# A change to a kernel

A Trainium2 kernel in raw Bass. Each change is traced through the code before it is run; then its result is given, and at the end why.

## The inputs

From the reference program:

~~~python
D_MODEL = 1024
BATCH = 1
SEQ = 256
DEPTH = 2
MEM_LEN = 256
EPS = 1e-6
RW_HEAD = 64
RW_HEADS = D_MODEL // RW_HEAD
RW_DECAY_LORA = 64
RW_AAA_LORA = 64
RW_MV_LORA = 32
RW_GN_EPS = 64e-5
GDN_HEAD = 128
GDN_HEADS = D_MODEL // GDN_HEAD
GDN_CONV = 4
GDN_CHUNK = 64
MLA_HEADS = 8
MLA_HEAD = D_MODEL // MLA_HEADS
MLA_Q_RANK = 256
MLA_KV_RANK = 256
IDX_HEADS = 8
IDX_HEAD = 64
TOPK_MAX = 256
Q_BLOCK = 128
XA_HEADS = 4
XA_HEAD = D_MODEL // XA_HEADS
D_FF = 2816
N_EXPERTS = 8
TOP_K = 2
D_FF_EXPERT = 3584
N_DENSE = (DEPTH + 1) // 2
N_MOE = DEPTH // 2
A_SPLITS = (D_MODEL, D_MODEL, D_MODEL, RW_DECAY_LORA, RW_AAA_LORA)
B_SPLITS = (3 * D_MODEL, GDN_HEADS, GDN_HEADS)
C_SPLITS = (MLA_Q_RANK, MLA_KV_RANK, IDX_HEAD, IDX_HEADS)
A_IN = sum(A_SPLITS)
B_IN = sum(B_SPLITS)
C_IN = sum(C_SPLITS)
G_IN = 3 * D_MODEL
D_IN = A_IN + B_IN + C_IN + G_IN
kernel_name = 'hybrid_rwkv7_gdn_dsa_moe_block'
~~~

The reference program's inputs, by name, type and shape:

~~~text
x: float32 [1, 256, 1024]
mem: float32 [1, 256, 1024]
norm_mix: float32 [2, 1024]
w_in: float32 [2, 1024, 9944]
rw_mu: float32 [2, 3200]
rw_w0: float32 [2, 1024]
rw_w2: float32 [2, 64, 1024]
rw_a0: float32 [2, 1024]
rw_a2: float32 [2, 64, 1024]
rw_k_k: float32 [2, 1024]
rw_k_a: float32 [2, 1024]
rw_r_k: float32 [2, 16, 64]
rw_gn_g: float32 [2, 1024]
rw_gn_b: float32 [2, 1024]
rw_v0: float32 [1, 1024]
rw_v1: float32 [1, 1024, 32]
rw_v2: float32 [1, 32, 1024]
gdn_conv: float32 [2, 4, 3072]
gdn_A_log: float32 [2, 8]
gdn_dt_bias: float32 [2, 8]
gdn_norm_g: float32 [2, 128]
mla_q_norm: float32 [2, 256]
mla_w_uq: float32 [2, 256, 1024]
mla_kv_norm: float32 [2, 256]
mla_w_uk: float32 [2, 256, 8, 128]
mla_w_uv: float32 [2, 256, 8, 128]
idx_w_q: float32 [2, 256, 512]
idx_k_g: float32 [2, 64]
idx_k_b: float32 [2, 64]
w_mix_out: float32 [2, 1024, 1024]
mem_norm: float32 [1024]
norm_xattn: float32 [2, 1024]
xa_w_q: float32 [2, 1024, 1024]
xa_w_kv: float32 [2, 1024, 2048]
xa_w_o: float32 [2, 1024, 1024]
norm_ffn: float32 [2, 1024]
ffn_w_gate: float32 [1, 1024, 2816]
ffn_w_up: float32 [1, 1024, 2816]
ffn_w_down: float32 [1, 2816, 1024]
moe_router: float32 [1, 1024, 8]
moe_w_gate: float32 [1, 8, 1024, 3584]
moe_w_up: float32 [1, 8, 1024, 3584]
moe_w_down: float32 [1, 8, 3584, 1024]
final_norm: float32 [1024]
~~~

## The kernel

This version passes the check below. Parts that the changes do not touch are left out, as marked.

~~~python
import itertools
import math
from contextlib import ExitStack
import numpy as np
import concourse.bass as bass
from concourse import mybir
F32 = mybir.dt.float32
ALU = mybir.AluOpType
ACT = mybir.ActivationFunctionType
AX = mybir.AxisListType
P = 128
D = 1024
T = 256
LAYERS = 2
KT = D // P
TT = T // P
EPS = 1e-6
RW_N = 64
RW_CHUNKS = T // RW_N
RW_PAIRS = D // P
GN_EPS = 64e-5
GH = D // P
TOPK = 64
FF = 2816
FE = 3584
NE = 8
A_IN, B_IN = 3 * D + 128, 3 * D + 16
C0 = A_IN + B_IN
G0 = C0 + 256 + 256 + 64 + 8
DECAY = math.exp(-0.5)
# ... lines 31 to 37 stand in the diff
PASSES = ((0, 0), (0, 1), (1, 0))
FILL, TAKEN = -3.0e38, -3.39e38
PARAMS = [("norm_mix", 8), ("mu", 25), ("w0", 8), ("a0", 8), ("k_k", 8), ("k_a", 8), ("r_k", 8),
          ("gn_g", 8), ("gn_b", 8), ("v0", 8), ("norm_xattn", 8), ("norm_ffn", 8), ("q_norm", 2),
# ... lines 42 to 48 left out
CONSTS = [("ident", 128), ("ones", 128), ("blk", 128), ("maskbd", 128), ("antibd", 128),
          ("maskGA", 128), ("maskGB", 128), ("gdnmask", 256), ("level", 64 * LEVELS), ("eye2", 64),
          ("fill", 512), ("cumask", 512), ("slot", T)]
# ... lines 52 to 55 left out
def make_consts():
# ... lines 57 to 61 left out
    c = {
        "ident": s == t, "ones": np.ones((P, P)), "blk": same, "maskbd": same, "antibd": ~same,
# ... lines 64 to 69 left out
    c["slot"] = np.arange(T)[None, :] + 1 + 0 * s
    c["cumask"] = (np.arange(2 * T)[None, :] % RW_N != 0) & (i[:, None] >= 0)
    q = i[:, None]
# ... lines 73 to 87 stand in the diff
        "mo_gat mo_GA mo_gtr mo_GT mo_y mo_sc mo_x").split()
class Counter:
    def __init__(self, sems):
# ... lines 91 to 93 left out
    def inc(self, name):
        self.sent[name] = self.sent.get(name, 0) + 1
        self.latest = name
        return self.sems[name], 1
    def last(self):
        return self.sems[self.latest], self._at(self.latest, self.sent[self.latest])
    def need(self, name, k=1, spare=0, view=None):
        n = self.seen[name, view] = self.seen.get((name, view), 0) + k
        return self._at(name, n - spare) if n > spare else None
    def skip(self, name, k, view=None):
        self.seen[name, view] = self.seen.get((name, view), 0) + k
# ... lines 105 to 113 left out
def build(nc, x, mem, consts, params, w_in, w2, a2, v1, v2, w_uq, w_uk, w_uv, w_qI, w_mix, xa_q, xa_kv, xa_o,
          ff_g, ff_u, ff_d, router, me_g, me_u, me_d, final_norm, v_first, out):
    ctx = ExitStack()
    with ctx:
        def sb(name, shape):
            return ctx.enter_context(nc.sbuf_tensor(name, shape, F32))
        S = {n: ctx.enter_context(nc.semaphore(n)) for n in SEMS}
# ... lines 121 to 130 stand in the diff
        rtmp = sb("rtmp", [P, 64])
        small = sb("small", [P, 80])
        yacc = sb("yacc", [P, KT, T])
        MIXF = 28608
        NORM_AT = 16384
        arena = sb("arena", [P, MIXF])
        at = 0
        def view(buf, start, *shape):
            v = buf[:, start:start + math.prod(shape)]
            names = "abcd"[:len(shape)]
            if len(shape) > 1:
                v = v.rearrange(f"p ({' '.join(names)}) -> p {' '.join(names)}", **dict(zip(names, shape)))
            return v
        def area(*shape):
            nonlocal at
            v = view(arena, at, *shape)
            at += math.prod(shape)
            assert at <= MIXF
            return v
        yflat = yacc[:, :, :].rearrange("p a b -> p (a b)")
        xn = view(arena, NORM_AT, TT, D)
# ... lines 152 to 157 left out
        tmp = area(16, T)
# ... lines 159 to 217 left out
        mt = area(6, T)
# ... lines 219 to 227 left out
        def parts(*shape):
            a = area(math.prod(shape)).bitcast(mybir.dt.bfloat16)
            return [view(a, i * math.prod(shape), *shape) for i in range(2)]
        w_parts = [parts(FFN_SLOT) for _ in range(FFN_BUFS)]
        pair_parts = [view(arena, b * FFN_SLOT, 2 * FFN_SLOT).bitcast(mybir.dt.bfloat16).rearrange("p (a h n) -> p a h n", a=2, h=2)
                      for b in range(0, FFN_BUFS, 2)]
# ... lines 234 to 238 left out
        at = NORM_AT + TT * D + D
        xtok = view(area(2 * D).bitcast(BF16), 0, 2, TT, D)
        pick = view(area(TT * T).bitcast(BF16), 0, 2, TT, T)
        ident_b = area(P // 2).bitcast(BF16)
        gpick, GT = area(TT, T), area(TT, T)
        xg = view(area(2 * KT * T).bitcast(BF16), 0, 2, 2, KT, T)
        sil = view(yflat, 0, 4, 2, T)
        yT = view(arena, NORM_AT, KT, T)
# ... lines 247 to 252 stand in the diff
        def pc(l, name, j=0):
            return par[:, l, PCOL[name] + j:PCOL[name] + j + 1]
        def b4(ap, n=4):
            return ap.unsqueeze(1).to_broadcast([ap.shape[0], n, ap.shape[1]])
        def bk(i, lo=0, w=512):
            return bank[i][:, lo:lo + w]
        def bk4(i):
            return bank[i][:, :].rearrange("p (a b) -> p a b", a=4)
        def slot_ap(s):
            return ring[:, s * SLOT:(s + 1) * SLOT]
# ... lines 263 to 356 left out
        def ffn_chunks(g, u, d, n):
            for f in range(0, n, 256):
# ... lines 359 to 361 left out
                yield [(0, (w // P, D), rows(d[f:f + w]), 0, P)]
# ... lines 363 to 367 left out
        def down_chunks(n, e):
            f = n % STEPS * FE_STEP
            for h in range(2):
                yield view_of((2, D)), rows(me_d[0, e, f + 256 * h:f + 256 * h + 256])
        def used(n, phase):
# ... lines 373 to 378 stand in the diff
            return used(n, (1, 1, 3, 3, 4, 5)[i])
        SIDE = {(1, 0): ("y", 0), (1, 1): ("y", 1), (1, 2): ("y", 2), (2, 0): ("y", 3), (2, 1): ("w", 0),
                (2, 2): ("s", 0), (3, 0): ("s", 1), (3, 1): ("s", 2), (3, 2): ("s", 3)}
        SIDE.update({(4 + i // 3, i % 3): ("g", i) for i in range(8)})
        def side_round(n, point):
            e, f = n // STEPS, n % STEPS
            kind, r = SIDE.get((f, point), (None, 0))
            if kind == "g":
                return (kind, e + 1, r) if e < NE - 1 else (None, 0, 0)
            if kind is not None and e:
# ... lines 389 to 395 stand in the diff
            def next(self, slots):
                s = self.pos % slots
                self.pos += 1
                need = self.last.get(s, -1) + 1
                self.last[s] = self.n
                self.n += 1
                return s, need
# ... lines 403 to 409 stand in the diff
        WITH_VRES, WITH_TANH = (4, 1), 3
        EARLY = 6
        WITH_FRONT, WITH_RECUR, WITH_BOTH, WITH_INVERT = (2, 3, 2, 2, 3, 3, 3, 1, 1, 1), (2, 2, 2, 2, 2, 2, 1, 1), 1, (1, 1)
# ... lines 413 to 440 left out
        def _(sp):
            sp.dma_start(par[:, :, :], params.rearrange("l p n -> p l n")).then_inc(S["par_dma"], 16)
            sp.dma_start(xt[:, :, :], x.rearrange("(a p) d -> p a d", p=P)).then_inc(S["in_dma"], 16)
            sp.dma_start(cs[:, :], consts).then_inc(S["par_dma"], 16)
            def load(chunk, slots, rounds=0):
                s, need = sp_s.next(slots)
                if need:
                    sp.wait_ge(S["weights_used"], rounds + need)
                landed[s] += 16 * sum(1 + (src.shape[-1] < shape[1]) for _, shape, src, _, _ in chunk)
                mix_due.append(landed[s])
                for col, shape, src, p0, np_ in chunk:
                    dst = slot_ap(s)[p0:p0 + np_, col:col + math.prod(shape)].rearrange("p (k n) -> p k n", k=shape[0])
                    sp.dma_start(dst[:, :, 0:src.shape[-1]], src).then_inc(S[f"slot{s}"], 16)
                    if src.shape[-1] < shape[1]:
                        sp.dma_start(dst[:, :, src.shape[-1]:], src).then_inc(S[f"slot{s}"], 16)
# ... lines 456 to 464 stand in the diff
                    sp.wait_ge(S["x_new"], 12 * l + 4)
                nff[0] += 1
                landed[b] += 16
                ffn_due.append(landed[b])
                return b
            for l in range(LAYERS):
                sp_s.phase()
                if l:
                    sp.wait_ge(S["w_lo"], nff[0])
                for i, ch in enumerate(mix_chunks(l)):
                    if not l and i == 2:
                        sp.dma_start(yacc[:, :, :].rearrange("p a b -> p (a b)").rearrange("p (a d) -> p a d", a=TT),
                                     mem.rearrange("(a p) d -> p a d", p=P)).then_inc(S["mem_dma"], 16)
                    if not l and i == MIX_SLOTS:
                        sp.dma_start(rout[:, :, :], rows(router)).then_inc(S["rout_dma"], 16)
                    if i == MIX_SLOTS:
                        if l:
                            sp.wait_ge(S["x_new"], 12)
                            sp.wait_ge(S["mem_dma"], 32)
                            sp.dma_start(vfirst, v_first.rearrange("p (a b) -> p a b", a=KT)).then_inc(S["mem_dma"], 16)
                        sp.dma_start(wl[0:64, :], w2[l]).then_inc(S["wl_dma"], 16)
                        sp.dma_start(wl[64:128, :], a2[l]).then_inc(S["wl_dma"], 16)
                    load(ch, MIX_SLOTS)
                base = nff[0]
                if l == 0:
                    for ch in ffn_chunks(ff_g[0], ff_u[0], ff_d[0], FF):
                        b = ring_free(0, base)
                        for _, shape, src, _, _ in ch:
                            sp.dma_start(view(ring, b * FFN_SLOT, *shape), src).then_inc(S[f"slot{b}"], 16)
            def load_moe(chunks):
                for dst, src in chunks:
                    b = ring_free(1, base)
                    sp.dma_start(dst(b), src).then_inc(S[f"slot{b}"], 16)
            for n in range(NE * STEPS):
# ... lines 499 to 505 stand in the diff
            load_moe(down_chunks(NE * STEPS - 1, NE - 1))
            for t in range(TT):
                sp.wait_ge(S["norm_x0"], 1 + 3 * LAYERS + t + 1)
                if t:
                    sp.wait_ge(S["norm_xn"], 1 + 3 * LAYERS + 1)
                sp.dma_start(out[t * P:(t + 1) * P, :], yflat[:, t * D:(t + 1) * D]).then_inc(S["in_dma"], 16)
            sp.wait_ge(S["in_dma"], 48)
        @block.tensor
        def _(pe):
            c = Counter(S)
            owed = [0]
            mix_seen = iter(mix_due)
            mm, tr_ = nc.tensor.matmul, nc.tensor.transpose
            def tr(o, i_):
                return tr_(o, i_, C("ident")[0:i_.shape[0], 0:i_.shape[0]])
            held = [False]
            def release(i):
                if owed[0] and not held[0]:
                    i.then_inc(S["weights_used"], owed[0])
                    owed[0] = 0
            def chunk(slots):
                s, _ = pe_s.next(slots)
                pe.wait_ge(S[f"slot{s}"], next(mix_seen))
# ... lines 529 to 710 left out
            def gdn_beside(l):
                slots = side_slots(l)
                slot = lambda: next(slots)
# ... lines 714 to 727 left out
            def front_rw(cp):
# ... lines 729 to 759 left out
                mm(bk(0), C("blk"), tw(5), start=True, stop=True).then_inc(S["rw_sums"], 1)
# ... lines 761 to 775 left out
            def rwkv(l):
# ... lines 777 to 814 left out
                pe.wait_ge(S["wl_dma"], 32 * (l + 1))
# ... lines 816 to 829 left out
                filled(recur_rw(1), None, side, 2)
                for i in range(4):
                    mm(bk(GN_BANK[i]), C("blk"), branch[:, 2 * i:2 * i + 2, :], start=True, stop=True).then_inc(S["gn_m"], 1)
# ... lines 833 to 839 stand in the diff
                unread(5, 1)
                pe.wait_ge(S["gn_y"], c.need("gn_y"))
            def recur_rw(g):
# ... lines 843 to 886 left out
            def front_gd(heads, bufs):
                gt, kq, dec, (b_bc, b_ss, b_kk, b_tr) = bufs
                for h in heads:
# ... lines 890 to 893 left out
                    mm(bk(b_ss), C("ones"), gt[:, 0:2, :], start=True, stop=True).then_inc(S["gd_ss"], 1)
# ... lines 895 to 1038 left out
            def mla(l, keys):
                pe.wait_ge(S["ml_sq"], c.need("ml_sq"))
                for i in range(4):
                    m = mm(bk(2, 256 * (i // 2), T), C("ones"), mt[:, i, :], start=i % 2 == 0, stop=i % 2 == 1)
                    if i == 3:
                        m.then_inc(S["ml_ss"], 1)
                    if i == 0:
                        release(m)
# ... lines 1047 to 1053 stand in the diff
                pe.wait_ge(S["ml_n"], c.need("ml_n"))
                for src in (cqk[:, 0:2], cqk[:, 2:4]):
                    w = chunk(MIX_SLOTS)
                    proj(w.rearrange("p (k n) -> p k n", k=2), 8, src, 2)
                    owed[0] += 1
                w = chunk(MIX_SLOTS)
                proj_tok(w.rearrange("p (k n) -> p k n", k=2), cqk[:, 2:4], 2, 4)
                owed[0] += 1
                w = chunk(MIX_SLOTS)
                proj(w[:, 0:1024].rearrange("p (k n) -> p k n", k=2), 4, cqk[:, 0:2], 2)
                owed[0] += 1
                pe.wait_ge(S["kI_n"], c.need("kI_n"))
                pe.wait_ge(S["proj_evac"], c.need("proj_evac", 0))
                for n in range(TT * 8):
                    qt, h = n // 8, n % 8
                    r = 64 * (h % 2)
                    due = c.need("ix_rl", 1, spare=4)
                    if due is not None:
                        pe.wait_ge(S["ix_rl"], due)
                    mm(bk(2 + h % 4, 0, 256), qI[r:r + 64, h // 2, qt * P:(qt + 1) * P], kI[r:r + 64, :], start=True, stop=True).then_inc(S["ix_full"], 1)
                pe.wait_ge(S["ix_rl"], c.need("ix_rl", 0))
                proj_chunks(4, feat)
                attention(8, 1, kf, vt, values_beside())
            def to_residual(src, merging=False):
                for i in range(4):
                    h, half = i // 2, i % 2
                    w = chunk(MIX_SLOTS).rearrange("p (k n) -> p k n", k=4)
                    for t in range(TT):
                        for k in range(4):
                            if merging and i < 2 and not t:
                                pe.wait_ge(S["merged"], c.need("merged"))
# ... lines 1085 to 1098 left out
            nff = [0]
            def weights_of(*shape):
                b = ff_slot(nff[0])
                nff[0] += 1
                pe.wait_ge(S["w_lo"], c.need("w_lo"))
# ... lines 1104 to 1338 left out
        def _(act):
# ... lines 1340 to 1679 left out
            def attention(heads, kt, masked, side=None):
# ... lines 1681 to 1688 left out
                for h in range(heads):
# ... lines 1690 to 1693 left out
                    sc.activation(PT[:, h % 2, :], bk(4 + h % 2), ACT.Copy).then_inc(*c.inc("at_PT"))
                    for d in range(kt):
# ... lines 1696 to 1698 left out
                        sc.activation(branch[:, j, :], bk(6 + j % 2, 0, T), ACT.Copy).then_inc(*c.inc("at_Of"))
# ... lines 1700 to 1703 left out
            def cross():
# ... lines 1705 to 1712 left out
                for h in range(4):
                    act.wait_ge(S["at_T"], c.need("at_T"))
                    act.wait_ge(*c.last())
                    sc.activation(PT[:, h % 2, :], bk(4 + h % 2), ACT.Copy).then_inc(*c.inc("at_PT"))
                    if h < 2:
                        weights(h + 2)
                    for j in (2 * h, 2 * h + 1):
                        act.wait_ge(S["at_O"], c.need("at_O"))
                        act.wait_ge(*c.last())
# ... lines 1722 to 1730 stand in the diff
                for _ in keys:
                    pass
                for n in range(8):
# ... lines 1734 to 1740 left out
                for n in range(16):
                    h = n % 8
                    act.wait_ge(S["ix_full"], c.need("ix_full"))
                    due = c.need("ix_free", 1, spare=4)
                    if due is not None:
                        act.wait_ge(S["ix_free"], due)
                    act.wait_ge(*c.last())
                    sc.activation(rl[n % 4], bk(2 + h % 4, 0, 256), ACT.Relu).then_inc(*c.inc("ix_rl"))
# ... lines 1749 to 1758 left out
            nff = [0]
            def high_part():
                n = nff[0]
                nff[0] += 1
                b = ff_slot(n)
                act.wait_ge(S[f"slot{b}"], ffn_due[n])
                due = c.need("wb_used", 1, spare=FFN_BUFS)
                if due is not None:
                    act.wait_ge(S["wb_used"], due)
                sc.activation(w_parts[b][0], ring[:, b * FFN_SLOT:(b + 1) * FFN_SLOT], ACT.Copy).then_inc(*c.inc("w_hi"))
# ... lines 1769 to 1776 left out
                            high_part()
                    if f < steps - 1 or more:
                        high_part()
# ... lines 1780 to 1792 stand in the diff
                    sc.activation(xg[:, e % 2, r // 4, k0:k0 + 2, :], bk(o).rearrange("p (a b) -> p a b", a=2), ACT.Copy).then_inc(S["mo_gat"], 1)
                def gate(q):
                    act.wait_ge(S["mo_used"], used(q // 2, q % 2))
# ... lines 1796 to 1799 left out
                def hidden_hi(q):
# ... lines 1801 to 1803 left out
                    sc.activation(act_parts[0][:, 2 * (q % 4):2 * (q % 4) + 2, :], sil[:, q % 4], ACT.Copy).then_inc(S["mo_ah"], 1)
                def outputs(e):
                    if e:
                        act.wait_ge(S["mo_yb"], 4 * e)
                    for b in range(4):
                        act.wait_ge(S["mo_used"], used(STEPS * (e + 1), 5) if e < NE - 1 else used(STEPS * NE, 1) + b)
                        sc.activation(yT[:, 2 * b:2 * b + 2, :], bk(3 + b).rearrange("p (a b) -> p a b", a=2), ACT.Copy).then_inc(S["mo_y"], 1)
                def turned(e, r, o=7, i=None):
# ... lines 1812 to 1815 left out
                    sc.activation(yb[:, r // 2, h * 512:(h + 1) * 512], bk(o), ACT.Copy).then_inc(S["mo_yb"], 1)
                def weights_of_slots(e, o=7):
# ... lines 1818 to 1820 left out
                    sc.activation(GT, bk(o).rearrange("p (a b) -> p a b", a=2), ACT.Copy).then_inc(S["mo_GT"], 1)
# ... lines 1822 to 1829 left out
                for part in range(2):
                    act.wait_ge(S["mo_tok"], 2 * part + 1)
                    sc.activation(xtok[:, part, 0, :], bank[4 + 2 * part][:, :].bitcast(BF16), ACT.Copy).then_inc(S["mo_xg"], 1)
# ... lines 1833 to 1865 left out
            act.wait_ge(S["par_dma"], 32)
            sc.activation(small[0:1, 78:79], par[0:1, 0, 0:1], ACT.Copy).then_inc(*c.inc("act_step"))
            act.wait_ge(S["in_dma"], 16)
            for l in range(LAYERS):
# ... lines 1870 to 1872 left out
                if not l:
                    act.wait_ge(S["mem_dma"], 16)
# ... lines 1875 to 1884 left out
                for k in (0, 4):
                    if k:
                        act.wait_ge(S["feat_half"], c.need("feat_half", 4))
                    sc.activation(feat_parts[0][:, k:k + 4], feat[:, k:k + 4, :], ACT.Copy).then_inc(*c.inc("f_hi"))
                if l == 0:
                    high_part()
                    ffn(FF // 256)
# ... lines 1892 to 1895 left out
        def _(dve):
            c = Counter(S)
            v = nc.vector
            v.memset(small[:, 76:77], EPS).then_inc(*c.inc("dve_step"))
            dve.wait_ge(*c.last())
            def norm(src, gain=None, l=0, dst=None):
                norm_scale(src)
                norm_gain(gain, l, dst)
# ... lines 1904 to 1910 stand in the diff
                dve.wait_ge(S["norm_ss"], c.need("norm_ss"))
                v.tensor_scalar(small[:, 2 + t:3 + t], small[:, t:t + 1], 1.0 / D, EPS, ALU.mult, ALU.add).then_inc(*c.inc("norm_ms"))
                dve.wait_ge(*c.last())
# ... lines 1914 to 1916 left out
            def norm_scale(src):
                dve.wait_ge(S["norm_ss"], c.need("norm_ss", 2))
                v.tensor_scalar(small[:, 2:4], small[:, 0:2], 1.0 / D, EPS, ALU.mult, ALU.add).then_inc(*c.inc("norm_ms"))
# ... lines 1920 to 1935 left out
            def convs(l):
                for n in range(24):
# ... lines 1938 to 1941 left out
                    for i in range(1, 4):
                        if i == 2:
                            yield
                        v.scalar_tensor_tensor(dst, qkv[:, n + 1, i:i + T], pc(l, "conv", 24 * i + n), dst,
                                                 ALU.mult, ALU.add).then_inc(*c.inc("raw_free" if i == 3 else "dve_step"))
                        dve.wait_ge(*c.last())
                    yield
            def gated(g, first):
                c.skip("proj_evac", KT)
                for i in range(2):
# ... lines 1952 to 1955 left out
                    if not first:
                        v.tensor_tensor(yacc[:, t, :], yacc[:, t, :], branch[:, t, :], ALU.add).then_inc(*c.inc("dve_step"))
                        dve.wait_ge(*c.last())
            def inverted(sets, corners=False):
                q4 = lambda ap: ap.rearrange("p (a b) -> p a b", a=4)
                c.skip("inv_V", len(sets) if corners else 0)
                for b in range(LEVELS):
                    for i, (nt, xt_, vu, w) in enumerate(sets):
                        dve.wait_ge(S["inv_F"], c.need("inv_F"))
                        v.tensor_tensor(q4(w[:, b % 2, :]), q4(bk(2 + i, 0, T)), b4(C("level", 64 * b, 64 * b + 64)), ALU.mult).then_inc(*c.inc("inv_W"))
# ... lines 1966 to 1989 left out
            def front_rw(l, cp):
# ... lines 1991 to 2043 left out
                for p in range(2):
                    dve.wait_ge(S["rw_G"], c.need("rw_G"))
                    v.tensor_tensor(GA[:, s + p], bk4(0), b4(C("maskGA")), ALU.mult).then_inc(*c.inc("dve_step"))
                    dve.wait_ge(*c.last())
                    v.tensor_tensor(GB[:, s + p], bk4(1), b4(C("maskGB")), ALU.mult).then_inc(*c.inc("rw_N"))
# ... lines 2049 to 2051 left out
            def rwkv(l):
                pad_raw()
                for n in range(25):
                    dst = rkv[:, n, :] if n < 24 else lora
                    dve.wait_ge(S["proj_evac"], c.need("proj_evac"))
                    v.tensor_tensor(dst, raw[:, n % 4, 2:258], raw[:, n % 4, 3:259], ALU.subtract).then_inc(*c.inc("dve_step"))
                    dve.wait_ge(*c.last())
                    v.scalar_tensor_tensor(dst, dst, pc(l, "mu", n), raw[:, n % 4, 3:259], ALU.mult, ALU.add).then_inc(*c.inc("raw_free"))
# ... lines 2060 to 2065 left out
                if l:
                    dve.wait_ge(S["mem_dma"], 48)
                    for j in range(KT):
                        d = tmp[:, 2 + j % 2, :]
                        v.tensor_tensor(d, vfirst[:, j, :], rkv[:, 16 + j, :], ALU.subtract).then_inc(*c.inc("dve_step"))
                        dve.wait_ge(*c.last())
                        dve.wait_ge(S["vres_sig"], c.need("vres_sig"))
                        v.tensor_tensor(d, d, tmp[:, j % 2, :], ALU.mult).then_inc(*c.inc("dve_step"))
                        dve.wait_ge(*c.last())
                        v.tensor_tensor(rkv[:, 16 + j, :], rkv[:, 16 + j, :], d, ALU.add).then_inc(*c.inc("vres_done"))
# ... lines 2076 to 2095 left out
                for i in range(4):
                    o, m = branch[:, 2 * i:2 * i + 2, :], tmp[:, 2 * i:2 * i + 2, :]
                    dve.wait_ge(S["gn_m"], c.need("gn_m"))
                    v.scalar_tensor_tensor(o, b2(GN_BANK[i]), -1.0 / 64, o, ALU.mult, ALU.add).then_inc(*c.inc("dve_step"))
                    dve.wait_ge(*c.last())
# ... lines 2101 to 2107 stand in the diff
                    o = branch[:, 2 * i:2 * i + 2, :]
                    dve.wait_ge(S["gn_sd"], c.need("gn_sd"))
                    v.tensor_tensor(o, o, tmp[:, 2 * i:2 * i + 2, :], ALU.mult).then_inc(*c.inc("dve_step"))
                    dve.wait_ge(*c.last())
                    for j in (2 * i, 2 * i + 1):
                        v.tensor_scalar(branch[:, j, :], branch[:, j, :], pc(l, "gn_g", j), pc(l, "gn_b", j), ALU.mult, ALU.add).then_inc(*c.inc("dve_step"))
                        dve.wait_ge(*c.last())
                    v.tensor_tensor(o, o, rkv[:, 8 + 2 * i:10 + 2 * i, :], ALU.add).then_inc(*c.inc("gn_y" if i == 3 else "dve_step"))
                    dve.wait_ge(*c.last())
                dve.wait_ge(S["gd_abs"], c.need("gd_abs"))
                v.tensor_tensor(ab[0:8, 2, :], ab[0:8, 2, :], ab[0:8, 3, :], ALU.add).then_inc(*c.inc("dve_step"))
# ... lines 2119 to 2121 left out
                for t in range(TT):
                    s = slice(t * P, t * P + P)
                    v.tensor_tensor_scan(g8[0:8, s], C("ones")[0:8, :], ab[0:8, 2, s], 0.0, ALU.mult, ALU.add).then_inc(*c.inc("gd_g" if t else "dve_step"))
                    dve.wait_ge(*c.last())
                gated(gate_rw, True)
            def recur_rw(g):
# ... lines 2128 to 2133 left out
                for q in range(RW_CHUNKS):
# ... lines 2135 to 2139 left out
                    if q < RW_CHUNKS - 1:
                        dve.wait_ge(S["rc_S"], c.need("rc_S"))
                        if q:
                            v.tensor_tensor(Stmp, q4(4), Sst[q % 2], ALU.add).then_inc(*c.inc("dve_step"))
# ... lines 2144 to 2149 left out
            def front_gd(l, heads, bufs):
                t2 = lambda ap: ap.rearrange("p (a b) -> p a b", a=2)
                gt, kq, dec, (b_bc, b_ss, b_kk, b_tr) = bufs
                for h in heads:
                    q_, k_ = qkv[:, h, 0:T], qkv[:, 8 + h, 0:T]
                    dve.wait_ge(S["gd_eg"], c.need("gd_eg"))
                    for t in range(TT):
                        v.tensor_scalar(dec[:, t, :], bk(b_bc, t * P, P), gbt[:, t, h:h + 1], 0.0, ALU.subtract, ALU.min).then_inc(*c.inc("dve_step"))
                        dve.wait_ge(*c.last())
                    v.tensor_scalar(small[:, 24 + h:25 + h], gbt[:, 0, h:h + 1], -1.0, bk(b_bc, P - 1, 1), ALU.mult, ALU.add).then_inc(*c.inc("gd_dif"))
# ... lines 2160 to 2210 left out
            def recur_gd(g):
                for t in range(TT):
# ... lines 2213 to 2215 left out
                    else:
                        dve.wait_ge(S["gr_in"], c.need("gr_in"))
                        v.tensor_tensor(gR, src, bk4(0), ALU.subtract).then_inc(*c.inc("dve_step"))
# ... lines 2219 to 2234 left out
            def attention(heads, masked, merge):
                neg = negm.rearrange("p a b -> p (a b)")
                def largest(h):
                    dve.wait_ge(S["at_L"], c.need("at_L"))
                    if masked:
                        v.tensor_tensor(Lm[:, h % 2, :], bk(2 + h % 2), neg, ALU.add).then_inc(*c.inc("dve_step"))
# ... lines 2241 to 2281 left out
            def mla(l):
                dve.wait_ge(S["proj_evac"], c.need("proj_evac", 6))
                v.tensor_tensor(mt[:, 0:4, :], cqk, cqk, ALU.mult).then_inc(*c.inc("ml_sq"))
                dve.wait_ge(*c.last())
                dve.wait_ge(S["kI_m"], c.need("kI_m"))
                v.scalar_tensor_tensor(kI, bk(3, 0, T), -1.0 / 64, kI, ALU.mult, ALU.add).then_inc(*c.inc("dve_step"))
# ... lines 2288 to 2300 stand in the diff
                dve.wait_ge(*c.last())
                v.tensor_scalar(kI, kI, pc(l, "kI_b"), None, ALU.add).then_inc(*c.inc("kI_n"))
                dve.wait_ge(*c.last())
                dve.wait_ge(S["ml_ss"], c.need("ml_ss"))
                dve.wait_ge(S["ml_sd"], c.need("ml_sd"))
                v.reciprocal(mt[:, 0:2, :], mt[:, 2:4, :]).then_inc(*c.inc("dve_step"))
                dve.wait_ge(*c.last())
                for i in range(4):
                    gain = pc(l, "q_norm", i) if i < 2 else pc(l, "kv_norm", i - 2)
                    v.scalar_tensor_tensor(cqk[:, i, :], cqk[:, i, :], gain, mt[:, i // 2, :], ALU.mult, ALU.mult).then_inc(*c.inc("ml_n" if i == 3 else "dve_step"))
                    dve.wait_ge(*c.last())
                c.skip("proj_evac", 44)
                for n in range(16):
                    qt, h = n // 8, n % 8
                    dve.wait_ge(S["ix_rl"], c.need("ix_rl"))
                    w_ = wI[:, qt, h:h + 1]
                    if h == 0:
                        v.tensor_scalar(score[:, qt, :], rl[n % 4], w_, None, ALU.mult).then_inc(*c.inc("ix_free"))
                        dve.wait_ge(*c.last())
                    else:
                        v.scalar_tensor_tensor(score[:, qt, :], rl[n % 4], w_, score[:, qt, :], ALU.mult, ALU.add).then_inc(*c.inc("ix_free"))
                        dve.wait_ge(*c.last())
                v.tensor_tensor(score, score, C("fill").rearrange("p (a b) -> p a b", a=2), ALU.add).then_inc(*c.inc("dve_step"))
# ... lines 2324 to 2330 left out
                v.tensor_scalar(negm, score, (FILL + TAKEN) / 2, -1.0, ALU.is_le, ALU.add).then_inc(*c.inc("dve_step"))
                dve.wait_ge(*c.last())
                v.scalar_tensor_tensor(negm, negm, 1e30, C("fill").rearrange("p (a b) -> p a b", a=2), ALU.mult, ALU.add).then_inc(*c.inc("dve_step"))
# ... lines 2334 to 2337 left out
                def merge(h):
# ... lines 2339 to 2341 left out
                    v.tensor_tensor(yacc[:, h, :], yacc[:, h, :], gate_ml[:, h, :], ALU.add).then_inc(*c.inc("merged"))
                    dve.wait_ge(*c.last())
                attention(8, True, merge)
            def residual():
                for h in range(2):
                    for t in range(TT):
                        dve.wait_ge(S["mix_full"], c.need("mix_full"))
                        o = xt[:, t, h * 512:(h + 1) * 512]
                        v.tensor_tensor(o, bk(4 + 2 * h + t), o, ALU.add).then_inc(*c.inc("x_new"))
                        dve.wait_ge(*c.last())
            nf = [0]
            nff = [0]
            def low_part():
                b = ff_slot(nff[0])
                nff[0] += 1
                dve.wait_ge(S["w_hi"], c.need("w_hi"))
                v.tensor_tensor(w_parts[b][1], ring[:, b * FFN_SLOT:(b + 1) * FFN_SLOT], w_parts[b][0], ALU.subtract
                                ).then_inc(*c.inc("w_lo"))
            def ffn(steps, e=None, more=False):
# ... lines 2361 to 2375 left out
                dve.wait_ge(S["ffn_full"], FF // P + 1)
                for t in range(TT):
                    for h in range(2):
                        o = xt[:, t, h * 512:(h + 1) * 512]
                        if e is None:
                            v.tensor_tensor(o, bk(4 + 2 * t + h), o, ALU.add).then_inc(*c.inc("x_new"))
# ... lines 2382 to 2385 left out
            def route():
# ... lines 2387 to 2391 left out
                def first_max(src, m, s):
# ... lines 2393 to 2396 left out
                    for t in range(TT):
                        v.tensor_tensor_scan(cum[:, t, :], C("ones")[:, 0:NE], s[:, t, :], 0.0, ALU.mult, ALU.add).then_inc(*c.inc("dve_step"))
# ... lines 2399 to 2403 left out
                v.scalar_tensor_tensor(l2, s1, -1e30, lg, ALU.mult, ALU.add).then_inc(*c.inc("dve_step"))
                dve.wait_ge(*c.last())
                first_max(l2, m2, s2)
                v.tensor_tensor(small[:, 42:44], m2, m1, ALU.subtract).then_inc(*c.inc("rt_d"))
                v.tensor_tensor(mk, s1, s2, ALU.add).then_inc(*c.inc("mo_m"))
# ... lines 2409 to 2414 left out
                v.tensor_scalar(p2, e2, 1.0, None, ALU.add).then_inc(*c.inc("dve_step"))
# ... lines 2416 to 2424 left out
                v.tensor_tensor(gates[:, :, :], s1, s2, ALU.add).then_inc(*c.inc("dve_step"))
# ... lines 2426 to 2435 left out
            def picked(e):
                if e >= 2:
                    dve.wait_ge(S["mo_g0"], 8 * (e - 1))
                for t in range(TT):
                    i = v.tensor_scalar(pick[:, e % 2, t, :], C("slot"), rm[:, t, e:e + 1], None, ALU.is_equal)
# ... lines 2441 to 2451 stand in the diff
                    b = (4 * (q // 2) + 2 + q % 2) % 3
                    v.tensor_tensor(sil[:, q % 4], bk(b).rearrange("p (a b) -> p a b", a=2), sil[:, q % 4], ALU.mult).then_inc(S["mo_act"], 1)
                def scattered(e, r, o=7):
# ... lines 2455 to 2457 left out
                    v.tensor_tensor(x_, bk(o), x_, ALU.add).then_inc(S["mo_x"], 1)
                def weighted(e):
                    if e:
                        dve.wait_ge(S["mo_gtr"], e)
                    for t in range(TT):
                        i = v.tensor_scalar(gpick[:, t, :], C("slot"), rm[:, t, e:e + 1], gates[:, t, e:e + 1], ALU.is_equal, ALU.mult)
# ... lines 2464 to 2468 left out
                v.tensor_copy(ident_b, C("ident")).then_inc(*c.inc("mo_xT"))
# ... lines 2470 to 2505 left out
            dve.wait_ge(S["par_dma"], 32)
            dve.wait_ge(S["in_dma"], 16)
            for l in range(LAYERS):
                norm(xt, "norm_mix", l, feat)
                if not l:
                    dve.wait_ge(S["mem_dma"], 16)
# ... lines 2512 to 2523 left out
                for k in (0, 4):
                    dve.wait_ge(S["f_hi"], c.need("f_hi"))
                    v.tensor_tensor(feat_parts[1][:, k:k + 4], feat[:, k:k + 4, :], feat_parts[0][:, k:k + 4], ALU.subtract).then_inc(*c.inc("f_lo"))
# ... lines 2527 to 2575 left out
~~~

## The check

Each version is built for the chip and then run in the instruction-level simulator with its race detector on. The run must end, and the outputs must be finite and agree with the reference within bounds. A version can fail by a data race, a semaphore race, a deadlock, NaN or inf, wrong values, a read of memory that it has not written, or a refusal by the build. The simulator fills memory that was never written with NaN and refuses most reads of bytes that still belong to an earlier tile. The race detector takes semaphore waits and drains, with what follows from them, as order. Queue order serves between TensorE's matmuls and transposes, except in the row-tile case below; on another engine it does not order a compute instruction's write after an earlier compute instruction's read, whatever the distance. It also counts as data races, when nothing orders them, two engines on one PSUM bank and 32-partition quadrant, reads included; two matmuls from different row tiles of one tiling mode into one bank and quadrant; and two Pool instructions in which different Q7 cores both read or both write the same 16 partitions, the cores being counted from each operand's start partition. A wait on an engine's compute instruction covers its earlier compute instructions. Most reads of SBUF or PSUM bytes last written under another tensor's name are refused, padding included.

## Change 1, to the kernel above

~~~diff
--- before.py
+++ after.py
@@ -31,7 +31,7 @@
 SLOT = 2048
 MIX_SLOTS = 4
 TAPS = 260
-FFN_SLOT, FFN_BUFS = 2048, 6
+FFN_SLOT, FFN_BUFS, MOE_BUFS = 2048, 6, 8
 LEAST = 96
 FE_STEP = 512
 STEPS = FE // FE_STEP
@@ -73,15 +73,15 @@
     k = np.arange(T)[None, :]
     c["fill"] = np.concatenate([np.where(k <= q + P * a, 0.0, FILL) for a in range(TT)], 1)
     return np.concatenate([np.asarray(c[n], np.float32).reshape(P, w) for n, w in CONSTS], 1)
-SEMS = ("in_dma par_dma mem_dma wl_dma slot0 slot1 slot2 slot3 slot4 slot5 weights_used "
+SEMS = ("in_dma par_dma mem_dma wl_dma slot0 slot1 slot2 slot3 slot4 slot5 slot6 slot7 weights_used "
         "dve_step act_step norm_ss norm_ms norm_sd rout_dma norm_xn norm_x0 norm_r norm_T feat_ready feat_half x_new "
         "proj_full proj_evac raw_free gate_sig rkv_ready vlow_full vlow vres_full vres_sig vres_done "
         "rw_lora rw_sig rw_cum rw_exp rw_kk rw_kksq rw_bon rw_sums rw_nrm rw_sqrt rw_dec rw_fp rw_vv rw_fm rw_tr rw_G rw_tm rw_N "
         "inv_F inv_W inv_V inv_VU inv_VX inv_XT rc_P1 rc_R rc_U rc_UV rc_P2 rc_S rc_Sn rc_Of "
-        "gn_m gn_sq gn_v gn_var gn_sd gn_y merged "
+        "gn_m gn_sq gn_var gn_sd gn_y merged "
         "gd_ab gd_abs gd_g gd_gT gd_sq gd_ss gd_sqrt gd_pool gd_bc gd_eg gd_fm gd_kk gd_dif gd_dec gd_N gd_tr gd_tm "
         "gr_in gr_R gr_V gr_Vs gr_S gr_Ss gr_O gr_Of gt_sq gt_ss gt_ms gt_sd "
-        "ml_sq ml_ss ml_ms ml_sd ml_n kI_m kI_v kI_var kI_ms kI_sd kI_n ix_full ix_rl ix_free "
+        "ml_sq ml_ss ml_ms ml_sd ml_n kI_m kI_v kI_n ix_full ix_rl ix_free "
         "at_L at_max at_exp at_p at_T at_PT at_O at_Of mix_full "
         "w_hi w_lo wb_used f_hi act_f ffn_full silu act_t f_lo rt_full rt_d rt_e "
         "mo_xT mo_tok mo_m mo_A mo_yb mo_g0 mo_xg mo_used mo_act mo_tr mo_ah mo_al "
@@ -121,10 +121,12 @@
         bank = [ctx.enter_context(nc.psum_tensor(f"bank{i}", [P, 512], F32)) for i in range(8)]
         xt = sb("xt", [P, TT, D])
         feat = sb("feat", [P, KT, T])
+        slots_at = nc.sbuf_base
         memf = sb("memf", [P, KT, T])
+        ring = sb("ring", [P, MIX_SLOTS * SLOT + 27 * TAPS])
         cs = sb("cs", [P, NCONST])
         par = sb("par", [P, LAYERS, NPAR])
-        ring = sb("ring", [P, MIX_SLOTS * SLOT + 27 * TAPS])
+        slots8 = nc.alloc_sbuf_tensor_at("slots8", [P, MOE_BUFS * FFN_SLOT], F32, offset=slots_at)[:, :].rearrange("p (a n) -> p a n", a=MOE_BUFS)
         wl = sb("wl", [P, D])
         gates = sb("gates", [P, TT, NE])
         rout = sb("rout", [P, KT, NE])
@@ -247,6 +249,7 @@
         yb = feat[:, :, :].rearrange("p a b -> p (a b)").rearrange("p (a d) -> p a d", a=TT)
         mk, rm = area(TT, NE), area(TT, NE)
         cnt, widths = area(NE), area(NE).bitcast(mybir.dt.int32)
+        final_gain = area(D)
         def C(name, a=0, b=None):
             lo, w = CCOL[name]
             return cs[:, lo + a:lo + (w if b is None else b)]
@@ -373,6 +376,18 @@
             return (6 * n - 2 if n else 0) + 1 + phase
         def ff_slot(n):
             return (n + (4 if n < 3 * (FF // 256) else 1)) % FFN_BUFS
+        DENSE = 3 * (FF // 256)
+        def load_slot(n):
+            return ff_slot(n) if n < DENSE else (4, 5, 0, 1, 2, 3, 6, 7)[(n - DENSE) % MOE_BUFS]
+        def slot_cols(b):
+            if b == 6:
+                return memf[:, :, :].rearrange("p a b -> p (a b)")
+            b -= b > 6
+            return ring[:, b * FFN_SLOT:(b + 1) * FFN_SLOT]
+        def slot_pair(b):
+            if b == 6:
+                return slots8[:, 0::MOE_BUFS - 1, :]
+            return slots8[:, b + 1:b + 3, :]
         def part_free(c):
             c -= FFN_BUFS
             n, i = (0, c) if c < 4 else ((c - 4) // 6 + 1, (c - 4) % 6)
@@ -389,7 +404,7 @@
                 return kind, e - 1, r
             return None, 0, 0
         def view_of(shape):
-            return lambda b: view(ring, b * FFN_SLOT, *shape)
+            return lambda b: view(slot_cols(b), 0, *shape)
         class Stream:
             def __init__(self):
                 self.n, self.last, self.count = 0, {}, [0] * MIX_SLOTS
@@ -403,7 +418,7 @@
             def phase(self):
                 self.pos = 0
         sp_s, pe_s = Stream(), Stream()
-        landed, mix_due, ffn_due = [0] * FFN_BUFS, [], []
+        landed, mix_due, ffn_due = [0] * MOE_BUFS, [], []
         FRONT_SIDE, INVERT_SIDE, RECUR_SIDE, NORM_SIDE = (4, 2, 2), (1, 1), 2, 3
         CONV_UNITS = 24 * 4 + 8
         GN_BANK = (5, 6, 2, 4)
@@ -456,9 +471,10 @@
             nff = [0]
             def ring_free(l, base):
                 n = nff[0]
-                b = ff_slot(n)
-                if n - base >= FFN_BUFS:
-                    sp.wait_ge(S["w_lo"], n - FFN_BUFS + 1)
+                b = load_slot(n)
+                depth = MOE_BUFS if l else FFN_BUFS
+                if n - base >= depth:
+                    sp.wait_ge(S["w_lo"], n - depth + 1)
                 elif b < MIX_SLOTS:
                     sp.wait_ge(S["weights_used"], sp_s.last[b] + 1)
                 else:
@@ -499,7 +515,7 @@
                 load_moe(moe_chunks(n, n // STEPS))
                 if n == 0:
                     sp.wait_ge(S["x_new"], 20)
-                    sp.dma_start(memf[:, 0:4, :].rearrange("p a b -> p (a b)"),
+                    sp.dma_start(final_gain,
                                  final_norm.partition_broadcast(P)).then_inc(S["par_dma"], 16)
                 else:
                     load_moe(down_chunks(n - 1, (n - 1) // STEPS))
@@ -833,7 +849,7 @@
                 fill(side, 4)
                 for i in range(4):
                     pe.wait_ge(S["gn_sq"], c.need("gn_sq"))
-                    mm(bk(GN_BANK[i]), C("blk"), tmp[:, 2 * i:2 * i + 2, :], start=True, stop=True).then_inc(S["gn_v"], 1)
+                    mm(bk(GN_BANK[i]), C("blk"), tmp[:, 2 * i:2 * i + 2, :], start=True, stop=True).then_inc(S["gn_m"], 1)
                     if i % 2:
                         fill(side, 4)
                 fill(side, 4)
@@ -1047,7 +1063,7 @@
                 mm(bk(3, 0, T), C("blk"), kI, start=True, stop=True).then_inc(S["kI_m"], 1)
                 fill(keys, 2)
                 pe.wait_ge(S["kI_v"], c.need("kI_v"))
-                mm(bk(3, T, T), C("blk"), mt[:, 4, :], start=True, stop=True).then_inc(S["kI_var"], 1)
+                mm(bk(3, T, T), C("blk"), mt[:, 4, :], start=True, stop=True).then_inc(S["kI_m"], 1)
                 for _ in keys:
                     pass
                 unread(4, 4)
@@ -1722,9 +1738,9 @@
                         sc.activation(branch[:, j, :], bk(6 + j % 2, 0, T), ACT.Copy).then_inc(*c.inc("at_Of"))
             def mla(l, keys):
                 fill(keys, 2)
-                act.wait_ge(S["kI_ms"], c.need("kI_ms"))
+                act.wait_ge(S["ml_ms"], c.need("ml_ms"))
                 act.wait_ge(*c.last())
-                sc.activation(mt[:, 5, :], mt[:, 4, :], ACT.Sqrt).then_inc(*c.inc("kI_sd"))
+                sc.activation(mt[:, 5, :], mt[:, 4, :], ACT.Sqrt).then_inc(*c.inc("ml_sd"))
                 act.wait_ge(S["ml_ms"], c.need("ml_ms"))
                 act.wait_ge(*c.last())
                 sc.activation(mt[:, 2:4, :], mt[:, 0:2, :], ACT.Sqrt).then_inc(*c.inc("ml_sd"))
@@ -1780,13 +1796,13 @@
             def moe():
                 made = [2]
                 def hi():
-                    b = ff_slot(nff[0])
-                    act.wait_ge(S[f"slot{b}"], ffn_due[nff[0]])
+                    b, r = ff_slot(nff[0]), load_slot(nff[0])
+                    act.wait_ge(S[f"slot{r}"], ffn_due[nff[0]])
                     nff[0] += 1
                     if made[0] >= FFN_BUFS:
                         act.wait_ge(S["mo_used"], part_free(made[0]))
                     made[0] += 1
-                    sc.activation(w_parts[b][0], ring[:, b * FFN_SLOT:(b + 1) * FFN_SLOT], ACT.Copy).then_inc(S["w_hi"], 1)
+                    sc.activation(w_parts[b][0], slot_cols(r), ACT.Copy).then_inc(S["w_hi"], 1)
                 def gathered(e, r, o=7):
                     act.wait_ge(S["mo_g0"], 8 * e + r + 1)
                     k0 = 2 * (r % 4)
@@ -1904,7 +1920,7 @@
             def weighed(src, t):
                 if t == 0:
                     dve.wait_ge(S["par_dma"], 48)
-                v.tensor_tensor(yflat[:, t * D:(t + 1) * D], src[:, t, :], memf[:, 0:4, :].rearrange("p a b -> p (a b)"),
+                v.tensor_tensor(yflat[:, t * D:(t + 1) * D], src[:, t, :], final_gain,
                                 ALU.mult).then_inc(*c.inc("dve_step"))
                 dve.wait_ge(*c.last())
             def scale_last(t):
@@ -2101,7 +2117,7 @@
                     v.tensor_tensor(m, o, o, ALU.mult).then_inc(*c.inc("gn_sq"))
                     dve.wait_ge(*c.last())
                 for i in range(4):
-                    dve.wait_ge(S["gn_v"], c.need("gn_v"))
+                    dve.wait_ge(S["gn_m"], c.need("gn_m"))
                     v.tensor_scalar(tmp[:, 2 * i:2 * i + 2, :], b2(GN_BANK[i]), 1.0 / 64, GN_EPS, ALU.mult, ALU.add).then_inc(*c.inc("gn_var"))
                     dve.wait_ge(*c.last())
                 for i in range(4):
@@ -2288,13 +2304,13 @@
                 dve.wait_ge(*c.last())
                 v.tensor_tensor(mt[:, 4, :], kI, kI, ALU.mult).then_inc(*c.inc("kI_v"))
                 dve.wait_ge(*c.last())
-                dve.wait_ge(S["kI_var"], c.need("kI_var"))
-                v.tensor_scalar(mt[:, 4, :], bk(3, T, T), 1.0 / 64, EPS, ALU.mult, ALU.add).then_inc(*c.inc("kI_ms"))
+                dve.wait_ge(S["kI_m"], c.need("kI_m"))
+                v.tensor_scalar(mt[:, 4, :], bk(3, T, T), 1.0 / 64, EPS, ALU.mult, ALU.add).then_inc(*c.inc("ml_ms"))
                 dve.wait_ge(*c.last())
                 v.tensor_scalar(mt[:, 0:2, :], bk(2).rearrange("p (a b) -> p a b", a=2), 1.0 / 256, EPS,
                                   ALU.mult, ALU.add).then_inc(*c.inc("ml_ms"))
                 dve.wait_ge(*c.last())
-                dve.wait_ge(S["kI_sd"], c.need("kI_sd"))
+                dve.wait_ge(S["ml_sd"], c.need("ml_sd"))
                 v.reciprocal(mt[:, 4, :], mt[:, 5, :]).then_inc(*c.inc("dve_step"))
                 dve.wait_ge(*c.last())
                 v.scalar_tensor_tensor(kI, kI, pc(l, "kI_g"), mt[:, 4, :], ALU.mult, ALU.mult).then_inc(*c.inc("dve_step"))
@@ -2441,11 +2457,10 @@
                 i.then_inc(*c.inc("mo_A"))
             def moe():
                 def lo_pair():
-                    b = ff_slot(nff[0])
+                    w, r = pair_parts[ff_slot(nff[0]) // 2], load_slot(nff[0])
                     nff[0] += 2
                     dve.wait_ge(S["w_hi"], nff[0])
-                    w = pair_parts[b // 2]
-                    v.tensor_tensor(w[:, :, 1], view(ring, b * FFN_SLOT, 2, FFN_SLOT), w[:, :, 0], ALU.subtract).then_inc(S["w_lo"], 2)
+                    v.tensor_tensor(w[:, :, 1], slot_pair(r), w[:, :, 0], ALU.subtract).then_inc(S["w_lo"], 2)
                 def product(q):
                     dve.wait_ge(S["silu"], FF // P + q + 1)
                     dve.wait_ge(S["mo_used"], used(q // 2, 2 + q % 2))
~~~

### Trace

1. Hunks in order.
- Constants: `MOE_BUFS = 8` is added.
- `SEMS`: `slot6 slot7` are added. `gn_v`, `kI_var`, `kI_ms` and `kI_sd` are dropped.
- Allocation: `ring` moves next to `memf`, and `slots8` is placed at `slots_at` over both.
- `final_gain = area(D)` is added in the arena.
- `DENSE`, `load_slot`, `slot_cols` and `slot_pair` are added.
- `view_of` goes through `slot_cols`, and `landed` grows to 8 entries.
- `ring_free`: the slot map and the reuse depth change.
- `final_norm` now lands in `final_gain`.
- PE: `gn_v` becomes `gn_m`, and `kI_var` becomes `kI_m`.
- ACT `mla`: `ml_ms` and `ml_sd` replace the kI pair. ACT `moe.hi`: the source becomes `slot_cols(r)`.
- DVE: `weighed`, the gn and kI waits, and `lo_pair` change. `lo_pair` now reads `slot_pair(r)`.

2. Geometry. `memf` holds 8*256 = 2048 fp32 per partition. `ring` holds 4*2048 + 27*260 = 15212. From `slots_at` the pair spans 17260 elements, and `slots8` spans 8*2048 = 16384, so it ends inside `ring`. Row 0 of `slots8` is `memf`, and row j is ring columns (j-1)*2048 onward. Slot 7 is ring columns 12288 to 14336, which is within 15212. The alias adds no bytes of its own. Each name in the pair is a separate tensor: `memf` and `ring` come from `sb`, `slots8` from `alloc_sbuf_tensor_at`.

3. Do the slot maps agree? `DENSE` = 3*11 = 33.
- n=33: `ff_slot` = 34%6 = 4, `load_slot` = 4.
- n=34: 5 and 5. n=35: 0 and 0. n=38: 3 and 3.
- n=39: `ff_slot` = 4, `load_slot` = 6. n=40: 5 and 7.
- n=41: 0 and 4.

Work buffers still cycle by six and landing slots by eight. Pairs start at odd n, so their landing slots are (4,5), (0,1), (2,3), (6,7). `slot_pair(4)` takes rows 5 and 6, which are ring 4 and 5. `slot_pair(6)` takes `slots8[:, 0::7, :]`, rows 0 and 7, which are `memf` and ring 6. The addresses are right and the shape [128,2,2048] matches `w[:, :, 0]`.

4. Can a landing overwrite a slot still in use? At n=41 the depth is 8 and base is 33, so the load waits `w_lo` >= 34. Chunk 33 is then split. Its low part waited for `w_hi`, so ACT has finished reading too. At n=49 it waits 42, one round later. Reuse closes.

5. Does the first load of slot 6 hit live `memf` data? For n=39, n-base = 6 is below 8 and b=6 is not below `MIX_SLOTS`, so the local wait is the printed `x_new` one, 12+4 = 16. `x_new` 16 precedes the end of cross attention. The loop, however, issues `moe_chunks(0)`, then waits `x_new` 20 at n==0. `down_chunks` yields two chunks and a step has six, so `moe_chunks(0)` brings four: 33 to 36. Chunk 39 comes after the wait for 20, which also guarded the old write into `memf`. The full cross residual is finished by then.

6. Does `final_gain` fit, and is it free? From `at` = 16384+2048+1024 = 19456: `xtok` ends at 21504, `pick` at 22016, `ident_b` at 22080, `gpick` and `GT` at 23104, `xg` at 27200, `mk` and `rm` at 27232, `cnt` and `widths` at 27248, and `final_gain` at 28272, below 28608. It is written after `x_new` 20 and read after `par_dma` 48, both under `arena`. No printed MoE view covers those columns.

7. Merged semaphores.
- `gn_m`: PE sends four, then four more gated by `gn_sq`. DVE's counter asks 1 to 4, then 5 to 8. One engine increments, in order.
- `kI_m`: the second matmul waits `kI_v`, which DVE issues after consuming the first count. DVE's waits are for 1, then 2.
- `ml_ms`: DVE raises it twice with a self-wait between. ACT waits for 1, then 2.
- `ml_sd`: ACT raises it for `mt[:, 5]`, waits on `c.last()`, then raises it for `mt[:, 2:4]`. DVE asks for 1 before the first reciprocal and 2 before the second.

Each count names one increment, so no semaphore race follows.

8. Who writes the bytes that `lo_pair` reads, and under which name? SP's `load_moe` issues `sp.dma_start(dst(b), src)` with `dst` from `view_of`, that is `view(slot_cols(b), 0, *shape)`. `slot_cols` returns a slice of `ring`, or `memf` for 6. These bytes are last written as `ring` or `memf`. ACT reads `slot_cols(r)`, the same name, so `hi` is fine. DVE executes `v.tensor_tensor(w[:, :, 1], slot_pair(r), w[:, :, 0], ALU.subtract)`, and `slot_pair` returns `slots8[...]` in every branch. No printed line writes through `slots8`.

9. Is there any path where the read is under the right name? `low_part` still reads `ring`, but `moe` uses `lo_pair`. With `made = [2]`, chunks 33 and 34 may have their high parts made by the ordinary path. The first `lo_pair` then reads rows of `slots8` whether it starts at 33 or 35, and those rows were loaded as `ring`. The check refuses most reads of bytes last written under another tensor's name. All `lo_pair` reads are affected, starting with ring slots and later with `memf` in slot 6.

10. Operand legality: DVE reads SBUF fp32 with a row step of 7*2048 = 14336 elements inside the partition, which fits the 16-bit step field that the Trainium skill's SBUF page describes. The pattern stays within `slots8`, so the build has no printed cause to refuse.

11. Weighing. Addresses, reuse depth, the `x_new` gate and the merged semaphores hold on the printed lines. The certain fault is step 8: on every schedule the first `lo_pair` reads `slots8` bytes last written as `ring`. The forecast is that the run stops there with a refused read of another tensor's data, before any value is compared.

Verdict before the run: it reads memory that it has not written, or goes out of bounds (chance of passing: 8 in 100).

### Result

The version read memory that it had not written, or went out of bounds.

~~~text
RuntimeError: Attempt to read data for sbuf tensor slots8_49 (id: 12) accessed memory that's potentially conflicting with
  - ring (line 119, 
~~~

## Trying a fix

Step 8 of the trace found this fault: `lo_pair` reads `slots8`, the message's `slots8_49` (id 12), over bytes that `load_moe` landed as `ring`, the conflicting name. The message is cut after "line 119". The read must use the landing tensors' names; `high_part` also reads `ring`, so renaming the landings is riskier.

~~~diff
--- before.py
+++ after.py
@@ -122,10 +122,8 @@
         xt = sb("xt", [P, TT, D])
         feat = sb("feat", [P, KT, T])
-        slots_at = nc.sbuf_base
         memf = sb("memf", [P, KT, T])
         ring = sb("ring", [P, MIX_SLOTS * SLOT + 27 * TAPS])
         cs = sb("cs", [P, NCONST])
         par = sb("par", [P, LAYERS, NPAR])
-        slots8 = nc.alloc_sbuf_tensor_at("slots8", [P, MOE_BUFS * FFN_SLOT], F32, offset=slots_at)[:, :].rearrange("p (a n) -> p a n", a=MOE_BUFS)
         wl = sb("wl", [P, D])
         gates = sb("gates", [P, TT, NE])
@@ -385,8 +383,4 @@
             b -= b > 6
             return ring[:, b * FFN_SLOT:(b + 1) * FFN_SLOT]
-        def slot_pair(b):
-            if b == 6:
-                return slots8[:, 0::MOE_BUFS - 1, :]
-            return slots8[:, b + 1:b + 3, :]
         def part_free(c):
             c -= FFN_BUFS
@@ -2461,5 +2455,10 @@
                     nff[0] += 2
                     dve.wait_ge(S["w_hi"], nff[0])
-                    v.tensor_tensor(w[:, :, 1], slot_pair(r), w[:, :, 0], ALU.subtract).then_inc(S["w_lo"], 2)
+                    if r == 6:
+                        v.tensor_tensor(w[:, 0, 1], slot_cols(6), w[:, 0, 0], ALU.subtract)
+                        i = v.tensor_tensor(w[:, 1, 1], slot_cols(7), w[:, 1, 0], ALU.subtract)
+                    else:
+                        i = v.tensor_tensor(w[:, :, 1], view(ring, r * FFN_SLOT, 2, FFN_SLOT), w[:, :, 0], ALU.subtract)
+                    i.then_inc(S["w_lo"], 2)
                 def product(q):
                     dve.wait_ge(S["silu"], FF // P + q + 1)
~~~

Pairs starting at slots 4, 0 and 2 lie side by side in `ring`. The pair at 6 takes `memf` and `ring` columns 12288 to 14336 in two instructions with disjoint outputs. The single increment of 2 on the second covers the first, so `w_lo` counts stay as they were. Eight landing slots remain. The remaining risk is what the refusal hid: a left-out use of `memf`, the ring tail or the `final_gain` columns. The printed gates make that unlikely. Chance of passing: 84 in 100.

The patched version passed the check.

The run confirms that reads through `ring` and `memf` are accepted and that eight landing slots and the single increment of 2 hold; the patched version was not run on a chip. The patch only quiets the check: the same bytes are split as before. It gives up the one-instruction low part for the pair at slot 6, and `slots8` with it. That renaming the landings would be riskier rests partly on the left-out hand-over into MoE. The `final_gain` and semaphore hunks were not tested alone.

## Why change 1 failed

The deciding rule is the check's: most reads of SBUF or PSUM bytes last written under another tensor's name are refused, and `lo_pair`'s was. In the kernel before the change, `lo_pair` read `view(ring, b * FFN_SLOT, 2, FFN_SLOT)`, the name under which the bytes were written.

Only the checker objects: the addresses are the intended ones, and `w_hi` orders the read. The repair cures no wrong byte. No run on a chip is shown for either version.

The trace in hindsight. The forecast was right and for the right cause. Step 8 decided it, and step 2 had already noted that the three names are separate tensors. Recounted and correct are 17260 and 16384 elements, the slot maps from n=33 to n=41, the waits for 34 and 42, and the end of `final_gain` at 28272 below 28608. Step 9 partly rests on left-out lines of the hand-over into MoE, but its point holds for either start. The message confirms the conflict with `ring`; its text is cut, so a conflict with `memf` is not shown. The patched version keeps the deeper landing ring, `final_gain` and the merged semaphores, which supports steps 3 to 7 in the simulator.

To carry over. When a change lays a second tensor over existing ones, list the name used by each writer and each reader of those bytes. For most reads, correct addresses and semaphores do not satisfy this check if a read's name differs from that of the last write to its bytes. Reading under the writer's names does, even where that takes one instruction per tensor, and so do slices of one allocation.
